# A change to a kernel

A Trainium2 kernel in Tile. Each change is traced through the code before it is run; then its result is given, and at the end why.

## The inputs

From the reference program:

~~~python
D_MODEL = 1024
BATCH = 1
SEQ = 1024
DEPTH = 1
DEC_BATCH = 8
DEC_SEQ = 1
PAST_LEN = 8192
PAGE_SIZE = 128
META = 16
CHUNK = 64
CONV_W = 4
M_HEADS = 4
M_DK = 128
M_DV = 256
G_HEADS = 8
G_DK = 128
G_DV = 128
M_QK = M_HEADS * M_DK
M_V = M_HEADS * M_DV
G_QK = G_HEADS * G_DK
G_V = G_HEADS * G_DV
D_MIX = M_V + G_V
CONV_CH = 2 * G_QK + G_V
IN_SIZES = (M_QK, M_QK, M_V, M_V, M_V, M_HEADS, M_HEADS, G_QK, G_QK, G_V, G_V, G_HEADS, G_HEADS)
IN_COLS = sum(IN_SIZES)
IN_SPLITS = tuple(int(s) for s in np.cumsum(IN_SIZES)[:-1])
EPS = 1e-6
kernel_name = "hymba_mlstm_gdn_decoder_step"
_drawn_inputs = setup_inputs
def setup_inputs(seed: int = 0) -> dict:
    key = jax.random.key(seed)
    ks = jax.random.split(key, 20)
    nrm = jax.random.normal
    dt = jnp.exp(jax.random.uniform(ks[17], (DEPTH, G_HEADS), minval=np.log(1e-3), maxval=np.log(1e-1)))
    return {
        "x_prompt": nrm(ks[0], (BATCH, SEQ, D_MODEL), jnp.float32),
        "x_sample": nrm(ks[1], (DEC_BATCH, DEC_SEQ, D_MODEL), jnp.float32),
        "state_mlstm_C": 0.1 * nrm(ks[2], (DEPTH, DEC_BATCH, M_HEADS, M_DK, M_DV), jnp.float32),
        "state_mlstm_n": 0.5 * nrm(ks[3], (DEPTH, DEC_BATCH, M_HEADS, M_DK), jnp.float32),
        "state_mlstm_m": 0.5 * nrm(ks[4], (DEPTH, DEC_BATCH, M_HEADS), jnp.float32),
        "state_gdn_S": 0.1 * nrm(ks[5], (DEPTH, DEC_BATCH, G_HEADS, G_DK, G_DV), jnp.float32),
        "state_gdn_conv": nrm(ks[6], (DEPTH, DEC_BATCH, CONV_W - 1, CONV_CH), jnp.float32),
        "meta_tokens": nrm(ks[7], (META, D_MODEL), jnp.float32),
        "norm_w": 1.0 + 0.05 * nrm(ks[8], (DEPTH, D_MODEL), jnp.float32),
        "w_in": nrm(ks[9], (DEPTH, D_MODEL, IN_COLS), jnp.float32) * D_MODEL ** -0.5,
        "b_igate": -2.0 + 0.1 * nrm(ks[10], (DEPTH, M_HEADS), jnp.float32),
        "b_fgate": 3.0 + 0.5 * nrm(ks[11], (DEPTH, M_HEADS), jnp.float32),
        "w_mlstm_norm": 1.0 + 0.05 * nrm(ks[12], (DEPTH, M_V), jnp.float32),
        "conv_w": nrm(ks[13], (DEPTH, CONV_W, CONV_CH), jnp.float32) * CONV_W ** -0.5,
        "a_log": jnp.log(jax.random.uniform(ks[14], (DEPTH, G_HEADS), minval=1.0, maxval=16.0)),
        "dt_bias": dt + jnp.log(-jnp.expm1(-dt)),
        "w_gdn_norm": 1.0 + 0.05 * nrm(ks[15], (DEPTH, G_DV), jnp.float32),
        "w_out": nrm(ks[16], (DEPTH, D_MIX, D_MODEL), jnp.float32) * D_MIX ** -0.5,
        "final_norm_w": 1.0 + 0.05 * nrm(ks[18], (D_MODEL,), jnp.float32),
    }
def setup_inputs(seed=0):
    import zlib
    import numpy as np
    out = dict(_drawn_inputs(seed))
    spreads = {}
    factors = {'w_mlstm_norm': 5.292, 'w_gdn_norm': 2.735}
    for name, (base, spread) in spreads.items():
        noise = np.random.default_rng([zlib.crc32(name.encode()), seed]).standard_normal(out[name].shape)
        drawn = base * np.exp(spread * noise) if base else spread * noise
        out[name] = __import__('jax').numpy.asarray(drawn.astype(out[name].dtype))
    for name, factor in factors.items():
        out[name] = (out[name] * factor).astype(out[name].dtype)
    return out
~~~

## The kernel

This version passes the check below. Parts that the changes do not touch are left out, as marked.

~~~python
from bisect import bisect_right
from contextlib import ExitStack
import numpy as np
import concourse.bacc as bacc
import concourse.bass as bass
import concourse.tile as tile
from concourse import mybir
from concourse._compat import with_exitstack
from concourse.bass_utils import run_bass_kernel_spmd
F32 = mybir.dt.float32
F32R = mybir.dt.float32r
I32 = mybir.dt.int32
# ... lines 13 to 15 left out
DRAM = bass.MemoryType.DRAM
P = 128
D = 1024
KT = D // P
META = 16
SEQ = 1024
NS = 8
TP = META + SEQ
NT = TP + NS
MH, GH = 4, 8
# ... lines 26 to 48 left out
class Plan:
# ... lines 50 to 53 left out
        self.done, self.place, self.read = {}, {}, {}
# ... lines 55 to 64 left out
    def split(self, t, size, old=None):
        pitch = t.ap[0][0] if old is not None else 1 << 40
        self.parts[t.tensor.name] = pitch, size
        if old:
            for i in range(pitch // size + 1):
                self.read[t.tensor.name, i] = self.read.get(old, 0.0)
# ... lines 71 to 146 left out
        if any(self.key(x) in self.psum for x in (*ins, out)):
# ... lines 148 to 150 left out
        self.read[t.tensor.name] = self.old[t.tensor.name] = self.read.get(old, 0.0) + self.LAT
# ... lines 152 to 159 left out
    def room(self, tag, bufs):
        names = self.banks.get(tag)
        return self.last.get(names[-bufs], (0.0, ""))[0] + self.LAT if names else 0.0
    def add(self, gen, wait=0.45):
        self.threads.append([gen, 0.0, wait])
# ... lines 165 to 207 left out
class Ring:
    def __init__(self, plan, make, bufs):
        self.plan, self.make, self.idle, self.names = plan, make, list(range(bufs)), {}
    def can(self, k=1):
        return len(self.idle) >= k
    def get(self, *args):
        i = self.idle.pop(0)
        t = self.make(i, *args)
        self.old, self.names[i] = self.names.get(i), t.tensor.name
        self.plan.follow(t, self.old)
        return i, t
    def free(self, i):
        self.idle.append(i)
# ... lines 221 to 223 left out
ISPLIT = (8, 10, 12)
RISE = (4, 6, 3)
# ... lines 226 to 231 stand in the diff
        t += [QG + P * h, KG + P * h, VG + P * h]
    for h in range(MH):
# ... lines 234 to 238 left out
def chunk(c):
    return (0, META) if c == 0 else (META + P * (c - 1), P)
@with_exitstack
def hymba_kernel(ctx: ExitStack, tc: tile.TileContext, a: dict, o: dict):
    nc = tc.nc
    plan = Plan()
    dve, act, pool, pe = (
        Engine(plan, n, e) for n, e in (("dve", nc.vector), ("act", nc.scalar), ("pool", nc.gpsimd), ("pe", nc.tensor)))
    sp = Engine(plan, "sp", nc.sync)
    ctx.enter_context(tc.manual_schedule())
    cp = ctx.enter_context(tc.tile_pool(name="cp", bufs=1))
    dr = ctx.enter_context(tc.tile_pool(name="dr", bufs=1, space=DRAM))
    ps = ctx.enter_context(tc.tile_pool(name="ps", bufs=4, space=PSUM))
# ... lines 252 to 256 left out
    def room(tag):
        return plan.room(tag, BANKS[tag])
    def pst(name):
        return bank("s", name)
    def pst2(name):
        return bank("k", name)
    ident = cp.tile([P, P], F32, name="ident")
# ... lines 264 to 277 left out
    wp = ctx.enter_context(tc.tile_pool(name="wp", bufs=2))
    wrs = []
    def load_w(src, name, wr=None):
# ... lines 281 to 286 left out
        def split(ks, part, eng=dve):
            if not hl:
                hl.extend(wp.tile([P, KT, P], F32R, tag=f"w{i}", name=f"w{i}{name}") for i in "hl")
            wh, wl = hl
            if part == 0:
                act.copy(wh[:, ks], wr[:, ks])
            else:
                eng.tensor_tensor(out=wl[:, ks], in0=wr[:, ks], in1=wh[:, ks].bitcast(F32), op=ALU.subtract)
# ... lines 295 to 302 left out
    def project(name, block, b, hl, evac, need=None, end=None, apart=False):
        (c0, n), (wh, wl) = block, hl
        ks = [i for i in range(NCH) if chunk(i)[0] < c0 + n and sum(chunk(i)) > c0]
        yield lambda: all(("xc", i) in done for i in ks)
        yield max(xdone[i] for i in ks)
# ... lines 308 to 317 left out
    def flush():
        while ready():
            need, evac, end = evacq.pop(0)
# ... lines 321 to 324 left out
    def late_evacs():
        while not (("x",) in done and not evacq):
            yield lambda: ready() or ("x",) in done and not evacq
            flush()
# ... lines 329 to 341 left out
    gp = ctx.enter_context(tc.tile_pool(name="gp", bufs=1))
# ... lines 343 to 356 left out
    wk = ctx.enter_context(tc.tile_pool(name="wk", bufs=2))
    ebuf = []
    for i in range(2):
        ebuf.append(gp.tile([P, 8, P], F32, name=f"ebuf{i}"))
    db = gp.tile([P, 8, P], F32, name="db")
    wa = gp.tile([P, 4, P], F32, name="wa")
    wb = gp.tile([P, 4, P], F32, name="wb")
    hst = gp.tile([P, GH + MH, 8], F32, name="hst")
    rsg = [(gp.tile([P, 1, 8], F32, name=f"rsm{h}"), 0) for h in range(MH)]
    rsg += [(gp.tile([P, GH, 8], F32, name="rsg"), h) for h in range(1)]
    rsg += [(rsg[MH][0], h) for h in range(1, GH)]
    rst = gp.tile([P, GH, 8], F32, name="rst")
# ... lines 369 to 371 left out
    h_d = dr.tile([2 * MH + GH, P, D], F32, name="h_d")
    hs = gp.tile([P, 16, NS], F32, name="hs")
    def w(tag, shape, name, bufs=2):
# ... lines 375 to 381 left out
        return Ring(plan, lambda i, shape, name, dt=F32: wk.tile([P] + shape, dt, tag=tags[i], name=name, bufs=1), bufs)
    r_cr = ring("cr", 6)
    r_kq, r_v, r_gm, r_N = ring("kq", 3), ring("v", 4), ring("gm", 3), ring("N", 2)
    done = set()
    def has(*key):
        return lambda: key in done
# ... lines 388 to 450 left out
        for _ in range(n):
# ... lines 452 to 492 left out
        for part, eng in ((0, act), (1, dve)):
# ... lines 494 to 605 left out
        C = gtile("C", [NCH, 16])
# ... lines 607 to 699 left out
    convs, tails = [], []
# ... lines 701 to 735 left out
    def in_turn(queue):
        for _ in range(3 * 3 * GH + 2 * (len(BLOCKS_FIRST) - len(BLOCKS_ALL))):
            yield lambda: queue
            yield from queue.pop(0)
    def gdn_jobs(h):
        tiles = []
# ... lines 742 to 747 left out
        for part in (1, 2, 0):
# ... lines 749 to 755 left out
        for c0, c1 in ((0, 3), (3, 6), (6, 9)):
# ... lines 757 to 764 left out
    hd = {}
# ... lines 766 to 769 left out
        hd[h] = dict(gm=gm, gi=gi)
# ... lines 771 to 773 left out
        gm, kq = hd[h]["gm"], hd[h, "P"][0]
        ni, N = r_N.get([NCH, P], f"N{h}")
        kap = w("kap", [4, NCH], f"kap{h}", bufs=4)
        hd[h].update(N=N, ni=ni, kap=kap)
# ... lines 778 to 815 left out
        hd[h].update(nd=nd, ed=ed)
# ... lines 817 to 874 left out
        for k, (rows, pt) in enumerate(pairs("W", n_, second, db, first, 32)):
# ... lines 876 to 878 left out
        for k, (rows, pt) in enumerate(pairs("E1", wa_, at, eb, second, 0)):
# ... lines 880 to 897 left out
    def gdn_chain(h):
        yield lambda: ("M", h) in done and ("P", h, 0) in done
        q_ = hd[h]
        (kq, v, ki, vi), gm, kap, em0, eb = hd[h, "P"], q_["gm"], q_["kap"], q_["em0"], ebuf[h % 2]
# ... lines 902 to 904 left out
        def prepare(c):
            c0, T = chunk(c)
            kc, qc = kq[:, 0, c0 : c0 + T], kq[:, 1, c0 : c0 + T]
            tp, sk, pm = pst(f"tp{h}_{c}"), None, None
# ... lines 909 to 925 left out
        for c in range(NCH):
            c0, T = chunk(c)
            kc, qc = kq[:, 0, c0 : c0 + T], kq[:, 1, c0 : c0 + T]
            kt, vt, pm, tp, sk = pre.pop(c)
# ... lines 930 to 972 left out
    srow = gp.tile([P, 4 * P], F32, name="srow")
# ... lines 974 to 976 left out
    def query_squares(h):
        q = hd[h, "P"][0][:, 1, META:TP]
        for i in range(4):
            yield "act"
            sq, turned = srow[:, 0 : 2 * P], srow[:, 2 * P : 4 * P]
# ... lines 982 to 984 left out
            dve.transpose(turned, sq)
            dve.tensor_reduce(squares[:, h, 8 * i : 8 * i + 8], turned.rearrange("p (b d) -> p b d", d=32), mybir.AxisListType.X, ALU.add)
        done.add(("Q", h))
    def query_norms():
        yield squares
        yield room("k")
        pt = pst2("qsum")
        pe.matmul(pt[:, 0 : 32 * GH], fold, squares.rearrange("p h b -> p (h b)"), start=True, stop=True)
        yield pt
        for r in range(4):
# ... lines 995 to 1003 stand in the diff
            blocks = o_.rearrange("p (c b j) -> p b c j", c=8, b=4)[:, b]
# ... lines 1005 to 1013 stand in the diff
            ki, kq = hd["m", h][0]
            plan.join(kq)
            yield hst
            rs = rsg[h][0][:, 0]
            pool.tensor_tensor(out=rs, in0=hst[:, h, :], in1=mhalf, op=ALU.pow)
            yield rs
            for c in range(8):
                yield "act"
                o_ = kq[:, :, META + P * c : META + P * c + P]
# ... lines 1023 to 1041 stand in the diff
        sp.dma_start(cs, a["s_conv"])
        yield cs
        act.copy(cn[:, :, :, 0:2], cs[:, :, :, 1:3])
        act.copy(cn[:, :, :, 2], usam)
        sp.dma_start(o["s_conv"], cn)
        u = w("sx", [3, 24, NS], "su", bufs=1)
        cwv = cw.rearrange("p (j t) -> p j t", t=4)
        def tap(t):
# ... lines 1050 to 1055 stand in the diff
        r_gm.free(gi1)
# ... lines 1057 to 1062 stand in the diff
        dve.tensor_tensor(out=sqs[:, 2], in0=k, in1=q, op=ALU.mult)
        yield sqs
        yield room("k")
        pt = pst2("ssum")
        pe.matmul(pt[:, 0 : 3 * 64], ones, sqs[:, 0:3].rearrange("p a h b -> p (a h b)"), start=True, stop=True)
# ... lines 1068 to 1074 stand in the diff
        dve.tensor_tensor(out=kn[:, :, 1], in0=q, in1=r[:, 3], op=ALU.mult)
        knf = kn.rearrange("p h i b -> p (h i b)")
# ... lines 1077 to 1079 left out
        eg = sgb[:, :, 20:28].rearrange("p b h -> p h b")
        vb_d = dr.tile([64, P], F32, name="vb_d")
# ... lines 1082 to 1093 stand in the diff
            at = pst2(f"sA{h}")
            for i in range(2):
                for b in range(NS):
                    g, j = divmod(b, 4)
                    g = P * (g + 2 * i)
                    pe.matmul(at[32 * j : 32 * j + 32, g : g + P], knf[:, 16 * h : 16 * h + 32], sb[i][:, b, :], start=True, stop=True)
            for i in range(2):
                pool.tensor_tensor(out=sb[i], in0=sb[i], in1=eg[:, h + i].unsqueeze(2).to_broadcast([P, NS, P]), op=ALU.mult)
            yield at
            for i in range(2):
                act.copy(srow[:, 256 * i : 256 * i + 256], at[:, 256 * i : 256 * i + 256])
            yield srow
            yield room("k")
            turned = pst2(f"sT{h}")
# ... lines 1108 to 1110 left out
            for i in range(2):
                hi = h + i
# ... lines 1113 to 1120 left out
                dve.tensor_tensor(out=sn[:, 4, hi], in0=sn[:, 4, hi], in1=sn[:, 5, hi], op=ALU.add)
            yield sn
            yield room("k")
            vp = pst2(f"svt{h}")
            pe.transpose(vp[0 : 2 * NS, 0:P], sn[:, 3, h : h + 2].rearrange("p h b -> p (h b)"), ident)
            vsb = wk.tile([2 * NS, P], F32, tag="vsb", name=f"vsb{h}")
            act.copy(vsb, vp[0 : 2 * NS, 0:P])
            sp.dma_start(vb_d[8 * h : 8 * h + 16], vsb)
            for i in range(2):
                sp.dma_start(vbs[i], vb_d[8 * (h + i) : 8 * (h + i) + 8].partition_broadcast(P))
            for i in range(2):
                hi, s_, vb = h + i, sb[i], vbs[i]
                yield s_
                yield vb
                for b in range(NS):
# ... lines 1136 to 1149 stand in the diff
        yield sn, 2.5
# ... lines 1151 to 1168 stand in the diff
            sc = MDK ** -0.5 if part == 1 else 1.0
            def evac(pt, c0, n):
                m = min(c0 + n, TP) - c0
                act.activation(d[:, c0 : c0 + m], pt[:, 0:m], AF.Copy, scale=sc)
# ... lines 1173 to 1187 stand in the diff
        gi, ew = r_gm.get([NCH, P], f"mgm{h}")
        ni, wq = r_N.get([NCH, P], f"mwq{h}")
        sp.dma_start(ew, rows_d[1, NCH * (8 + h) : NCH * (9 + h)].partition_broadcast(P))
# ... lines 1191 to 1202 left out
        yield has("mQ", h)
        kq = hd["m", h][0][1]
        yield kq
        qt = wq[:, 1:NCH, :].rearrange("p c t -> p (c t)")
        for c in range(0, SEQ, 512):
            pool.tensor_tensor(out=qt[:, c : c + 512], in0=qt[:, c : c + 512], in1=kq[:, 1, META + c : META + c + 512], op=ALU.mult)
# ... lines 1209 to 1218 stand in the diff
        def prepare(c):
            c0, T = chunk(c)
# ... lines 1221 to 1235 stand in the diff
                dve.tensor_tensor(out=pm, in0=up[:, 3 * P : 4 * P], in1=ew[:, c, :], op=ALU.mult)
            pre[c] = kt, va, pm, up
# ... lines 1238 to 1241 left out
        for c in range(NCH):
            T = chunk(c)[1]
            kt, va, pm, up = pre.pop(c)
            pe.matmul(up[:, 0:257], kt[0:T], va[0:T, 0:257], start=True, stop=True)
            if c > 0:
                nm = pst(f"mnm{h}_{c}")
                pe.matmul(nm[:, 0:257], wq[:, c, :], Cc[:, 0:257], start=True, stop=False)
                pe.matmul(nm[:, 0:257], pm, va[:, 0:257], start=False, stop=True)
            Cn = w("C", [258], f"C{h}_{c}")
# ... lines 1251 to 1289 left out
    def mlstm_sample():
# ... lines 1291 to 1294 left out
        decb = sgb[:, :, 0:4].rearrange("p b h -> p h b")
# ... lines 1296 to 1302 left out
        pt = pst2("msum")
# ... lines 1304 to 1306 left out
        dve.tensor_tensor(out=t[:, 3], in0=p2[:, 1], in1=decb, op=ALU.mult)
# ... lines 1308 to 1311 left out
        kw = t[:, 5]
        dve.tensor_tensor(out=kw, in0=k, in1=wsb, op=ALU.mult)
        dve.tensor_tensor(out=t[:, 6], in0=n0, in1=decb, op=ALU.mult)
# ... lines 1315 to 1336 stand in the diff
            qt = pst2(f"mqc{h}")
            for i in range(2):
                for b in range(NS):
                    g, j = divmod(b, 4)
                    g = P * (g + 2 * i)
# ... lines 1342 to 1386 stand in the diff
    NO = SEQ + NS
    HALF = SEQ // 2
# ... lines 1389 to 1392 left out
    y_d = dr.tile([GH, P, SEQ], F32, name="y_d")
    s_d = dr.tile([GH, P, HALF], F32, name="s_d")
    c_d = dr.tile([GH, P, 5, HALF], F32, name="c_d")
    for t, size in ((y_d, P * SEQ), (s_d, P * HALF), (c_d, 5 * P * HALF)):
        plan.split(t, size)
    slots = {}
    def slot(k):
        if k not in slots:
            r, n = (r_kq, 2) if k < 6 else (r_N, 1)
# ... lines 1402 to 1407 left out
    def gate(kt_, wcol):
# ... lines 1409 to 1414 left out
        hi, ht = r_gm.get([8, P], f"ht{kt_}")
# ... lines 1416 to 1427 left out
        for a_ in range(4):
            yield "dve"
            to = y[:, 0:SEQ].rearrange("p (c a i) -> p a c i", c=8, a=4)[:, a_]
# ... lines 1431 to 1464 left out
    def silu_evac(name, g, to=None):
        def evac(pt, c0, n):
            d = slice(c0 - META, c0 - META + n)
            ti, th = r_cr.get([354], f"th{name}_{c0}")
# ... lines 1469 to 1475 left out
    def z_job(h):
        def store(i, g, d):
            yield g
            if d.stop == NO:
                act.activation(gs[:, 8 + h, :], g[:, SEQ - d.start :], AF.Copy, scale=wgh)
                d = slice(d.start, SEQ)
                done.add(("z", h))
            sp.dma_start(g_d[h][:, d], g[:, 0 : d.stop - d.start])
            r_cr.free(i)
        def evac(pt, c0, n):
            i, g = r_cr.get([354], f"z{h}_{c0}")
# ... lines 1487 to 1489 left out
            plan.add(store(i, g, slice(c0 - META, c0 - META + n)))
        return dict(
            src=a["wt"][40 + h], name=f"z{h}", blocks=BLOCKS_GATE, need=r_cr.can, cond=None, evac=lambda: evac, end=None)
    def head_norms():
# ... lines 1494 to 1503 stand in the diff
            yield plan.read[t.tensor.name]
            sp.dma_start(t, o_d[h])
            yield rsg[MH + h][0]
            yield t
            for c in range(8):
# ... lines 1509 to 1516 stand in the diff
    def gate_jobs():
        def tile_(key, name):
            hd[key] = r_v.get([NO], name)
            return hd[key][1]
        for j in range(2 * MH):
            def evac_o(j=j):
                to = tile_(("to", j), f"to{j}")
                plan.add(gate(j, wmq[:, j : j + 1]))
                def evac(pt, c0, n):
                    d = slice(c0 - META, c0 - META + n)
                    act.activation(to[:, d], pt[:, 0:n], AF.Tanh, scale=0.5)
                return evac
            def end_z(j=j):
                r_v.free(hd["to", j][0])
                done.add(("zm", j))
            yield dict(src=a["wt"][48 + 2 * j], name=f"o{j}", blocks=BLOCKS_GATE, cond=r_v.can, evac=evac_o, end=None)
            yield dict(
                src=a["wt"][49 + 2 * j], name=f"zm{j}", blocks=BLOCKS_GATE, need=r_cr.can, cond=r_v.can,
                evac=lambda j=j: silu_evac(f"zm{j}", tile_(("mg", j), f"mg{j}"), hd["to", j][1]), end=end_z)
    ADD, SUB = ALU.add, ALU.subtract
    PRODUCTS = (
# ... lines 1538 to 1547 left out
    fwb = db.rearrange("p a b -> p (a b)")
    junk = wa.rearrange("p a b -> p (a b)")
# ... lines 1550 to 1569 stand in the diff
            plan.split(t, D, old.tensor.name)
            plan.war.add(t.tensor.name)
            region.extend(t[:, D * i : D * i + D] for i in range(8))
        done.add(("region",))
        yield from region[0:10]
    def weight_loads():
        where = places()
        for q in [((r, 1), i) for i in range(NI) for r in range(2)] + [((r, 0), i) for r in range(2) for i in range(NI)]:
            for t in where:
                if hasattr(t, "tensor"):
                    break
                yield t
            (r, c), i = q
            if c == 0:
                yield has("used", r, (2 - r) * i)
            raw[q] = t.rearrange("p (k c) -> p k c", k=2)
            sp.dma_start(raw[q], a["wo"][r, c, i])
            if len(raw) % 2 == 0:
                yield None
        done.add(("raw",))
    def pair(n):
        if n < DEEP:
            pairs.append([wp.tile([P, D], F32R, tag=f"w{i}", name=f"ow{i}{n}") if n < 2 else r_v.get([D], f"ow{i}{n}", F32R)[1] for i in "hl"])
            plan.war.update(t.tensor.name for t in pairs[n])
        return [t.rearrange("p (k c) -> p k c", k=2) for t in pairs[n % DEEP]]
    def right_sums():
        n, users = 0, []
        for p, ((b1, b2, op), _) in enumerate(PRODUCTS):
            for i in range(NI):
                yield lambda: (b1, i) in raw and (b2 is None or (b2, i) in raw)
                if b2 is None:
                    sources[n] = raw[b1, i]
                else:
# ... lines 1603 to 1610 stand in the diff
                        pool.tensor_tensor(out=src, in0=raw[b1, i], in1=raw[b2, i], op=op)
                    for k in range(2 if p >= 4 else 0):
                        yield "dve"
                        dve.tensor_tensor(out=src[:, k], in0=raw[b1, i][:, k], in1=raw[b2, i][:, k], op=op)
                    sources[n] = src
                    users.append(n)
                n += 1
    def right_splits():
        for n in range(NP * NI):
            yield lambda: n in sources
            yield has("item", n - (2 if n < 2 else DEEP))
            if n == 2:
                yield has("x")
                yield lambda: r_v.can(2)
            yield sources[n]
            wh, wl = pair(n)
            for k in range(2):
                act.copy(wh[:, k], sources[n][:, k])
            for k in range(2):
                dve.tensor_tensor(out=wl[:, k], in0=sources[n][:, k], in1=wh[:, k].bitcast(F32), op=ALU.subtract)
            right[n] = wh, wl
    def left_loads():
        for p in range(1, NP):
            t, c = LEFT[p]
            for k in range(8):
                yield lambda: ("used", p - 1, k) in done and (p == 1 or ("y", k) in done)
                sp.dma_start(slots[k][1].bitcast(F32), t[k] if c is None else t[k, :, c])
                done.add(("left", p, k))
    def left_splits():
        for p in range(1, NP):
            for k in range(8):
                yield has("left", p, k)
                high, low = slots[k]
                yield low
                yield "act"
                act.copy(high, low.bitcast(F32))
                yield high
                yield "dve"
                dve.tensor_tensor(out=low, in0=low.bitcast(F32), in1=high.bitcast(F32), op=ALU.subtract)
                done.add(("parts", p, k))
    def out_products():
        for p in range(NP):
# ... lines 1653 to 1657 left out
            for k, t in steps:
# ... lines 1659 to 1661 left out
                yield wl
                yield has("parts", p, k) if p else lambda: ("y", 8 + k) in done
# ... lines 1664 to 1671 stand in the diff
                    banks.append(bank(tag, f"op{p}_{t}"))
                for x, (l, r) in enumerate(((0, wh), (0, wl), (1, wh))):
# ... lines 1674 to 1678 left out
                if k == 7:
                    plan.add(drain(p, t, banks[t]))
                yield None
    def drain(p, t, pt):
        to = PRODUCTS[p][1]
        yield lambda: all(("xr", c, h, t) in done for c, h, _ in to) and (p == 0 or ("drain", p - 1, t) in done)
        for c, h, op in to:
# ... lines 1686 to 1688 left out
        done.add(("drain", p, t))
# ... lines 1690 to 1693 left out
        part = x_[:, HALF * h : HALF * h + HALF]
# ... lines 1695 to 1698 left out
        act.activation(junk, part, AF.Square, accum_out=st[:, last : last + 1])
# ... lines 1700 to 1730 left out
    def residual():
        yield has("region")
        for h in (1, 0):
            for t in range(4):
                yield has("used", 2 - h, t - (t > 1) if h else t)
                for c in range(2):
                    if h:
                        n = 2 * t + c
                        if n < 3:
                            x_ = region[(10, 11, 14)[n]]
                        else:
                            r = r_v if n < 5 else r_gm
                            yield lambda: len(pairs) == DEEP and r.can() and (n < 5 or ("y", 7) in done)
                            x_ = r.get([D], f"xr{c}_{t}")[1]
                            plan.split(x_, HALF, r.old)
                        xr[c, t] = x_
                    q0, hs_ = HALF * c + P * t, slice(HALF * h, HALF * h + HALF)
                    sp.dma_start(xr[c, t][:, hs_], a["x_p"][q0 : q0 + P, hs_])
                    done.add(("xr", c, h, t))
        xs_ = region[15][0:NS]
        sp.dma_start(xs_, a["x_s"])
        xr["s"] = xs_
        yield has("product", 3)
        sp.dma_start(fwb, a["final_w"].partition_broadcast(P))
        done.add(("fw",))
    def sample_rows():
# ... lines 1757 to 1761 left out
        yield lambda: "s" in xr and ("drain", 1, 3) in done
# ... lines 1763 to 1765 left out
        for h in range(2):
# ... lines 1767 to 1774 left out
            for j in range(4):
                part = x_[:, HALF * h : HALF * h + HALF]
# ... lines 1777 to 1790 left out
    def filler():
# ... lines 1792 to 1799 left out
        def loads(force=False):
            def split(j):
                if j not in whole or force or j == 0:
                    return j in whole
                low = loaded[j][0][1].tensor.name
                return pieces[0] >= whole[j] + 2 and plan.clock["pe"] >= plan.done[low][0] + LOADW
# ... lines 1806 to 1848 left out
    def chains():
        for h in range(GH):
            yield from gdn_chain(h)
        for h in range(MH):
            yield from mlstm_chain(h)
    def weights():
        for h in range(MH):
            yield from mlstm_weights(h)
    def samples():
        yield from gdn_sample()
        yield from mlstm_sample()
    def each(step):
        for h in range(GH):
            yield from step(h)
    plan.add(x_first())
    for i in range(5, NCH):
        plan.add(x_prep(i))
# ... lines 1866 to 1872 stand in the diff
_OUTS = {
    "y_p": (SEQ, D), "y_s": (NS, D), "p_C": (MH, P, 256), "p_n": (P, MH), "p_m": (1, MH), "p_S": (GH, P, P),
    "p_conv": (P, 24, 3), "s_C": (MH, 2, P, NS, P), "s_n": (P, MH, NS), "s_m": (NS, MH), "s_S": (GH, P, NS, P),
    "s_conv": (P, 24, NS, 3),
}
def layouts(inp):
# ... lines 1879 to 1881 left out
    def wtile(c0):
        return w_in[:, c0 : c0 + P].reshape(KT, P, P).transpose(1, 0, 2)
# ... lines 1884 to 1934 left out
~~~

## The check

Each version is built for the chip and then run in the instruction-level simulator with its race detector on. The run must end, and the outputs must be finite and agree with the reference within bounds. A version can fail by a data race, a semaphore race, a deadlock, NaN or inf, wrong values, a read of memory that it has not written, or a refusal by the build. The simulator fills memory that was never written with NaN and refuses most reads of bytes that still belong to an earlier tile. Tile gives a tile its slot at its first write; tiles of one tag take their slots in the order in which the code first writes them, while other ready work may be reordered; a deadlock over slots is found when the kernel is built. The race detector takes semaphore waits and drains, with what follows from them, as order. Queue order serves between TensorE's matmuls and transposes, except in the row-tile case below; on another engine it does not order a compute instruction's write after an earlier compute instruction's read, whatever the distance. It also counts as data races, when nothing orders them, two engines on one PSUM bank and 32-partition quadrant, reads included; two matmuls from different row tiles of one tiling mode into one bank and quadrant; and two Pool instructions in which different Q7 cores both read or both write the same 16 partitions, the cores being counted from each operand's start partition. A wait on an engine's compute instruction covers its earlier compute instructions. Most reads of SBUF or PSUM bytes last written under another tensor's name are refused, padding included.

## Change 1, to the kernel above

~~~diff
--- before.py
+++ after.py
@@ -226,6 +226,7 @@
 MERGE = 0.5
 SAMPLE = 1.5
 ZS = (1, 2, 2, 1, 0, 1, 1, 0)
+ORDERS = ((2, 3, 0, 1), (0, 1, 2, 3), (2, 3, 0, 1), (2, 3, 0, 1))
 def weight_tiles():
     t = []
     for h in range(GH):
@@ -995,9 +996,10 @@
             rows = slice(32 * r, 32 * r + 32)
             part = pt[rows, 0 : 32 * GH].rearrange("p (h c r) -> p h c r", h=GH, r=4)[:, :, :, r]
             dve.scalar_tensor_tensor(out=hst[rows, MH : MH + GH, :], in0=part, scalar=EPS * MDK, in1=hst[rows, MH : MH + GH, :], op0=ALU.mult, op1=ALU.add)
-    def store(k, o_):
+    def store(place, o_):
         yield r_gm.can
-        ti, turn = r_gm.get([D], f"turn{k}")
+        turns[0] += 1
+        ti, turn = r_gm.get([D], f"turn{turns[0]}")
         yield plan.read[turn.tensor.name]
         for b in range(4):
             yield "dve"
@@ -1005,9 +1007,9 @@
             dve.transpose(turn[:, 256 * b : 256 * b + 256].rearrange("p (c i) -> p c i", c=8), blocks)
         yield turn
         for a_ in range(4):
-            sp.dma_start(h_d[k].rearrange("(b j) (a x) -> a j b x", b=4, a=4)[a_], turn[32 * a_ : 32 * a_ + 32].rearrange("p (b x) -> p b x", b=4))
+            sp.dma_start(place.rearrange("(b j) (a x) -> a j b x", b=4, a=4)[a_], turn[32 * a_ : 32 * a_ + 32].rearrange("p (b x) -> p b x", b=4))
         r_gm.free(ti)
-        done.add(("H", k))
+    turns = [0]
     def stores():
         for h in range(MH):
             yield has("mC", h)
@@ -1023,19 +1025,28 @@
                 act.activation(o_, o_, AF.Copy, scale=rs[:, c : c + 1])
             yield kq
             for i in range(2):
-                yield from store(2 * h + i, kq[:, i, META:TP])
+                yield from store(h_d[2 * h + i], kq[:, i, META:TP])
+                done.add(("H", 2 * h + i))
             r_kq.free(ki)
     def rsqrt_wide(y, x, t):
         dve.tensor_scalar(y.bitcast(I32), x.bitcast(I32), -0.5, float(0x5F3759DF), op0=ALU.mult, op1=ALU.add)
         for _ in range(3):
+            yield "dve"
             dve.tensor_tensor(out=t, in0=y, in1=y, op=ALU.mult)
             dve.tensor_tensor(out=t, in0=t, in1=x, op=ALU.mult)
+            yield "dve"
             dve.tensor_scalar(t, t, -0.5, 1.5, op0=ALU.mult, op1=ALU.add)
             dve.tensor_tensor(out=y, in0=y, in1=t, op=ALU.mult)
+    def exchange(t, to, source, key):
+        yield t, 0.3
+        sp.dma_start(to, t)
+        if source is not None:
+            yield plan.read[t.tensor.name]
+            sp.dma_start(t, source)
+        done.add(key)
     def gdn_sample():
-        yield has("C", GH - 1)
+        yield lambda: ("I", GH - 1) in done and ("P", GH - 1, 0) in done and r_gm.can(2)
         sp.dma_start(o["p_conv"], pcv)
-        yield lambda: r_gm.can(2)
         gi0, cs = r_gm.get([24 * NS * 3], "scs")
         gi1, cn = r_gm.get([24 * NS * 3], "scn")
         cs, cn = (x.rearrange("p (j b t) -> p j b t", j=24, b=NS) for x in (cs, cn))
@@ -1050,6 +1061,7 @@
             return cwv[:, :, t : t + 1].to_broadcast([P, 24, NS])
         dve.tensor_tensor(out=u[:, 0], in0=cs[:, :, :, 0], in1=tap(0), op=ALU.mult)
         for t, src in ((1, cs[:, :, :, 1]), (2, cs[:, :, :, 2]), (3, usam)):
+            yield "dve"
             dve.tensor_tensor(out=u[:, 1], in0=src, in1=tap(t), op=ALU.mult)
             dve.tensor_tensor(out=u[:, 0], in0=u[:, 0], in1=u[:, 1], op=ALU.add)
         r_gm.free(gi0)
@@ -1057,6 +1069,7 @@
         act.activation(u[:, 1], u[:, 0], AF.Tanh, scale=0.5)
         dve.scalar_tensor_tensor(out=u[:, 2], in0=u[:, 1], scalar=1.0, in1=u[:, 0], op0=ALU.add, op1=ALU.mult)
         q, k, vv = (u[:, 2, 8 * i : 8 * i + 8, :] for i in range(3))
+        yield lambda: ("M", GH - 1) in done and ("C", GH - 2) in done
         sqs = wa.rearrange("p a b -> p (a b)")[:, 0:384].rearrange("p (a h b) -> p a h b", a=6, h=8)
         dve.tensor_tensor(out=sqs[:, 0], in0=k, in1=k, op=ALU.mult)
         dve.tensor_tensor(out=sqs[:, 1], in0=q, in1=q, op=ALU.mult)
@@ -1068,7 +1081,7 @@
         pt3 = pt[:, 0:192].rearrange("p (a h b) -> p a h b", a=3, h=8)
         r = wb.rearrange("p a b -> p (a b)")[:, 0:384].rearrange("p (a h b) -> p a h b", a=6, h=8)
         dve.tensor_scalar(r[:, 0:2], pt3[:, 0:2], 4 * EPS, None, op0=ALU.add)
-        rsqrt_wide(r[:, 2:4], r[:, 0:2], r[:, 4:6])
+        yield from rsqrt_wide(r[:, 2:4], r[:, 0:2], r[:, 4:6])
         dve.tensor_scalar(r[:, 3], r[:, 3], MDK ** -0.5, None, op0=ALU.mult)
         kn = w("skn", [8, 2, NS], "skn", bufs=1)
         dve.tensor_tensor(out=kn[:, :, 0], in0=k, in1=r[:, 2], op=ALU.mult)
@@ -1082,12 +1095,14 @@
         sn = sqs
         sb = (db, ebuf[0])
         for i in range(2):
+            yield plan.read[sb[i].tensor.name]
             sp.dma_start(sb[i], a["s_S"][i])
-        yield r_gm.can
+        yield lambda: ("C", GH - 1) in done and r_gm.can()
         gi, vb = r_gm.get([NS, P], "svb")
         yield plan.read[vb.tensor.name]
         vbs = ebuf[1], vb
         for h in range(0, GH, 2):
+            yield lambda: h == 0 or ("sS", h) in done and ("sS", h + 1) in done
             for x in (*sb, kn):
                 yield x
             yield room("k")
@@ -1136,14 +1151,7 @@
                     if b % 2 == 0:
                         yield "dve"
                     dve.scalar_tensor_tensor(out=s_[:, b], in0=vb[:, b], scalar=kn[:, hi, 0, b : b + 1], in1=s_[:, b], op0=ALU.mult, op1=ALU.add)
-                yield s_, 0.3
-                sp.dma_start(o["s_S"][hi], s_)
-            if h + 2 < GH:
-                yield plan.read[sb[0].tensor.name]
-                sp.dma_start(sb[0], a["s_S"][h + 2])
-            if h + 2 < GH:
-                yield plan.read[sb[1].tensor.name]
-                sp.dma_start(sb[1], a["s_S"][h + 3])
+                plan.add(exchange(s_, o["s_S"][hi], a["s_S"][hi + 2] if hi + 2 < GH else None, ("sS", hi + 2)))
         r_gm.free(gi)
         op_ = sn[:, 4]
         dve.tensor_tensor(out=sn[:, 0], in0=op_, in1=op_, op=ALU.mult)
@@ -1151,18 +1159,17 @@
         pt2 = pst2("sosum")
         pe.matmul(pt2[:, 0:64], ones, sn[:, 0].rearrange("p h b -> p (h b)"), start=True, stop=True)
         dve.tensor_scalar(sn[:, 1], pt2[:, 0:64].rearrange("p (h b) -> p h b", h=8), 1.0 / P, EPS, op0=ALU.mult, op1=ALU.add)
-        rsqrt_wide(sn[:, 2], sn[:, 1], sn[:, 0])
+        yield from rsqrt_wide(sn[:, 2], sn[:, 1], sn[:, 0])
         dve.tensor_tensor(out=hs[:, 8:16, :], in0=op_, in1=sn[:, 2], op=ALU.mult)
     msam = gp.tile([P, 4, MH, NS], F32, name="msam")
     def mlstm_jobs(h):
-        tiles = []
+        tiles = hd["m", h] = {}
         def dst(part):
-            if not tiles:
-                tiles.append(r_kq.get([2, TP], f"mkq{h}"))
             if part > 1:
-                tiles.append(r_v.get([TP], f"mv{h}_{part}"))
-                return tiles[-1][1]
-            hd["m", h] = tiles
+                tiles[part] = r_v.get([TP], f"mv{h}_{part}")
+                return tiles[part][1]
+            if 0 not in tiles:
+                tiles[0] = r_kq.get([2, TP], f"mkq{h}")
             return tiles[0][1][:, 1 - part, :]
         def evac_(part):
             d = dst(part)
@@ -1173,15 +1180,32 @@
                 if m < n:
                     act.activation(msam[:, part, h, :], pt[:, m:n], AF.Copy, scale=sc)
             return evac
-        for part in range(4):
+        order = ORDERS[h]
+        def end(part):
+            if part > 1:
+                plan.add(values(h, part))
+            elif part == 0:
+                done.add(("mQ", h))
+            if part == order[-1]:
+                done.add(("mP", h))
+        for n, part in enumerate(order):
             yield dict(
                 src=a["wt"][24 + 4 * h + part], name=f"m{h}_{part}", blocks=BLOCKS_ALL if part else BLOCKS_GATE,
-                cond=r_kq.can if part == 0 else r_v.can if part > 1 else None,
-                evac=lambda part=part: evac_(part),
-                end=(lambda: done.add(("mP", h))) if part == 3 else (lambda: done.add(("mQ", h))) if part == 0 else None)
+                cond=r_v.can if part > 1 else r_kq.can if not {0, 1} & set(order[:n]) else None,
+                evac=lambda part=part: evac_(part), end=lambda part=part: end(part))
+    def values(h, part):
+        v = hd["m", h][part][1]
+        yield v
+        place = v_d[2 * h + part - 2]
+        yield from store(place, v[:, META:TP])
+        yield place, 0.5
+        sp.dma_start(v[:, META:TP], place)
+        done.add(("mV", h, part))
+    v_d = dr.tile([2 * MH, P, D], F32, name="v_d")
+    plan.split(v_d, P * D)
     vas = [gp.tile([P, 258], F32, name=f"va{i}") for i in range(2)]
     def mlstm_weights(h):
-        yield lambda: ("mgates",) in done and ("I", GH - 1) in done
+        yield lambda: ("mgates",) in done and ("I" if h == 0 else "C", GH - 1) in done
         if h == 0:
             r_gm.idle += [3, 4]
         yield lambda: r_gm.can() and r_N.can()
@@ -1209,10 +1233,11 @@
         done.add(("mW", h))
         hd["w", h] = gi, ew, ni, wq
     def mlstm_chain(h):
-        yield lambda: ("mP", h) in done and ("mW", h) in done
-        (ki, kq), (v0i, v0), (v1i, v1) = hd["m", h]
+        yield lambda: all(k in done for k in (("mP", h), ("mW", h), ("mV", h, 2), ("mV", h, 3)))
+        (ki, kq), (v0i, v0), (v1i, v1) = (hd["m", h][k] for k in (0, 2, 3))
         gi, ew, ni, wq = hd["w", h]
-        yield v1
+        yield v0, 0.5
+        yield v1, 0.5
         yield wq
         plan.split(kq, P)
         pre = {}
@@ -1221,15 +1246,21 @@
             kc, qc = kq[:, 0, c0 : c0 + T], kq[:, 1, c0 : c0 + T]
             tp = pst(f"mtp{h}_{c}")
             pe.transpose(tp[0:T, 0:P], kc, ident)
-            for i, v_ in enumerate((v0, v1)):
-                pe.transpose(tp[0:T, P + P * i : 2 * P + P * i], v_[:, c0 : c0 + T], ident)
+            if c == 0:
+                for i, v_ in enumerate((v0, v1)):
+                    pe.transpose(tp[0:T, P + P * i : 2 * P + P * i], v_[:, c0 : c0 + T], ident)
             up = pst(f"mup{h}_{c}")
             if c > 0:
                 pe.matmul(up[:, 3 * P : 4 * P], kc, qc, start=True, stop=True)
             kt = w("kt", [P], f"mkt{h}_{c}")
             act.activation(kt[0:T], tp[0:T, 0:P], AF.Copy, scale=ws[0:T, c, h : h + 1])
             va = vas[c % 2]
-            act.copy(va[0:T, 0:256], tp[0:T, P : 3 * P])
+            if c == 0:
+                act.copy(va[0:T, 0:256], tp[0:T, P : 3 * P])
+            else:
+                for i, v_ in enumerate((v0, v1)):
+                    rows = v_[:, META:TP].rearrange("p (a c i) -> p c a i", a=4, c=8)[:, c - 1]
+                    act.copy(va[:, P * i : P * i + P].rearrange("p (a i) -> p a i", a=4), rows)
             pm = None
             if c > 0:
                 pm = w("pm", [P], f"mpm{h}_{c}")
@@ -1315,22 +1346,26 @@
         dve.tensor_tensor(out=t[:, 6], in0=t[:, 6], in1=kw, op=ALU.add)
         sp.dma_start(o["s_n"], t[:, 6])
         qf = q.rearrange("p h b -> p (h b)")
-        vb_d = dr.tile([MH, 2, NS, P], F32, name="mvb_d")
+        vb_d = dr.tile([2, MH, NS, P], F32, name="mvb_d")
         num = t[:, 8:10]
-        sb = (db, ebuf[0])
+        yield room("k")
+        vp = pst2("mvt")
+        pe.transpose(vp[0:64, 0:P], msam[:, 2:4].rearrange("p i h b -> p (i h b)"), ident)
+        vsb = wk.tile([64, P], F32, tag="vsb", name="mvsb")
+        act.copy(vsb, vp[0:64, 0:P])
+        sp.dma_start(vb_d.rearrange("i h b v -> (i h b) v"), vsb)
+        sb, vb = (db, ebuf[0]), ebuf[1]
+        def load_values(n):
+            if n:
+                yield plan.read[vb.tensor.name]
+            sp.dma_start(vb, vb_d[n % 2, n // 2].partition_broadcast(P))
+            done.add(("sv", n))
         for i in range(2):
             sp.dma_start(sb[i], a["s_C"][0, i])
+            done.add(("sC", 0, i))
+        plan.add(load_values(0))
         for h in range(MH):
-            yield room("k")
-            vp = pst2(f"mvt{h}")
-            vsb = wk.tile([2 * NS, P], F32, tag="vsb", name=f"mvsb{h}")
-            for i in range(2):
-                pe.transpose(vp[0:NS, P * i : P * i + P], msam[:, 2 + i, h], ident)
-            act.copy(vsb[0:NS], vp[0:NS, 0:P])
-            sp.dma_start(vb_d[h, 0], vsb[0:NS])
-            vsb = wk.tile([2 * NS, P], F32, tag="vsb", name=f"mvsc{h}")
-            act.copy(vsb[0:NS], vp[0:NS, P : 2 * P])
-            sp.dma_start(vb_d[h, 1], vsb[0:NS])
+            yield lambda: ("sC", h, 0) in done and ("sC", h, 1) in done
             for x in sb:
                 yield x
             yield room("k")
@@ -1342,45 +1377,41 @@
                     pe.matmul(qt[32 * j : 32 * j + 32, g : g + P], qf, sb[i][:, b, :], start=True, stop=True)
             for i in range(2):
                 pool.tensor_tensor(out=sb[i], in0=sb[i], in1=decb[:, h].unsqueeze(2).to_broadcast([P, NS, P]), op=ALU.mult)
-            vb = ebuf[1]
-            sp.dma_start(vb, vb_d[h, 0].partition_broadcast(P))
             yield qt
             for i in range(2):
                 act.copy(srow[:, 256 * i : 256 * i + 256], qt[:, 256 * i : 256 * i + 256])
-            yield srow
+            for i in range(2):
+                s_, n = sb[i], 2 * h + i
+                yield has("sv", n)
+                yield s_
+                yield vb
+                for b in range(NS):
+                    if b % 2 == 0:
+                        yield "dve"
+                    dve.scalar_tensor_tensor(out=s_[:, b], in0=vb[:, b], scalar=kw[:, h, b : b + 1], in1=s_[:, b], op0=ALU.mult, op1=ALU.add)
+                if n < 2 * MH - 1:
+                    plan.add(load_values(n + 1))
+                plan.add(exchange(s_, o["s_C"][h, i], a["s_C"][h + 1, i] if h + 1 < MH else None, ("sC", h + 1, i)))
             yield room("k")
             turned = pst2(f"mqT{h}")
             for g in range(4):
                 pe.transpose(turned[:, P * g : P * g + P], srow[:, P * g : P * g + P], ident)
             yield turned
             for i in range(2):
-                s_ = sb[i]
                 qc = turned[:, 256 * i + 8 * h : 256 * i + 8 * h + 33 * NS - 32 : 33]
                 dve.tensor_tensor(out=num[:, i, h], in0=qc, in1=decb[:, h], op=ALU.mult)
                 dve.tensor_tensor(out=t[:, 7, h], in0=t[:, 2, h], in1=msam[:, 2 + i, h], op=ALU.mult)
                 dve.tensor_tensor(out=num[:, i, h], in0=num[:, i, h], in1=t[:, 7, h], op=ALU.add)
-                yield s_
-                yield vb
-                for b in range(NS):
-                    if b % 2 == 0:
-                        yield "dve"
-                    dve.scalar_tensor_tensor(out=s_[:, b], in0=vb[:, b], scalar=kw[:, h, b : b + 1], in1=s_[:, b], op0=ALU.mult, op1=ALU.add)
-                yield s_, 0.3
-                if i == 0:
-                    sp.dma_start(vb, vb_d[h, 1].partition_broadcast(P))
-                sp.dma_start(o["s_C"][h, i], s_)
-            for i in range(2 if h + 1 < MH else 0):
-                yield plan.read[sb[i].tensor.name]
-                sp.dma_start(sb[i], a["s_C"][h + 1, i])
         dve.tensor_tensor(out=t[:, 10:12], in0=num, in1=num, op=ALU.mult)
         yield t
         ms = pst2("mms")
         for i in range(2):
             pe.matmul(ms[:, 0:32], ones, t[:, 10 + i].rearrange("p h b -> p (h b)"), start=i == 0, stop=i == 1)
+        done.add(("sums",))
         dve.tensor_scalar(t[:, 4], t[:, 4], EPS, None, op0=ALU.mult)
         dve.scalar_tensor_tensor(
             out=t[:, 4], in0=ms[:, 0:32].rearrange("p (h b) -> p h b", h=MH), scalar=1.0 / 256, in1=t[:, 4], op0=ALU.mult, op1=ALU.add)
-        rsqrt_wide(t[:, 12], t[:, 4], t[:, 13])
+        yield from rsqrt_wide(t[:, 12], t[:, 4], t[:, 13])
         for i in range(2):
             dve.tensor_tensor(out=hs[:, i : 8 : 2, :], in0=num[:, i], in1=t[:, 12], op=ALU.mult)
         done.add(("samples",))
@@ -1494,10 +1525,10 @@
         yield lambda: all(("C", h) in done for h in range(GH))
         yield from query_norms()
         yield hst
-        rsqrt_wide(rsg[MH][0], hst[:, MH : MH + GH], rst)
+        yield from rsqrt_wide(rsg[MH][0], hst[:, MH : MH + GH], rst)
         for h in range(GH):
             done.add(("rs", MH + h))
-    def turns():
+    def gdn_rows():
         for h in range(GH):
             yield lambda: ("rs", MH + h) in done and ("I", GH - 1) in done and r_gm.can()
             ti, t = r_gm.get([8, P], f"o{h}")
@@ -1509,8 +1540,9 @@
                 yield "act"
                 act.activation(t[:, c], t[:, c], AF.Copy, scale=rsg[MH + h][0][:, rsg[MH + h][1], c : c + 1])
             yield t
-            yield from store(8 + h, t.rearrange("p c t -> p (c t)"))
+            yield from store(h_d[8 + h], t.rearrange("p c t -> p (c t)"))
             r_gm.free(ti)
+            done.add(("H", 8 + h))
     def gdn_gates():
         for h in range(GH):
             yield from gate(8 + h, wgh)
@@ -1550,20 +1582,21 @@
     raw, right, sources, xr, region, pairs = {}, {}, {}, {}, [], []
     DEEP = 3
     def places():
-        yield has("samples")
-        for e in ebuf:
-            yield e.rearrange("p a b -> p (a b)")
         for i in range(2):
             yield has("split", i)
             t = wp.tile([P, 2 * HALF], F32, tag="wr", name=f"wout{i}")
             plan.read[t.tensor.name] = plan.read.get(wrs[-2], 0.0)
             wrs.append(t.tensor.name)
+            yield plan.read[t.tensor.name]
             yield t
         yield lambda: all(("y", k) in done for k in (5, *range(8, 16))) and r_gm.can(2)
         for i in range(2):
             t = r_gm.get([D], f"wout{2 + i}")[1]
             yield plan.read[t.tensor.name]
             yield t
+        yield has("samples")
+        for e in ebuf:
+            yield e.rearrange("p a b -> p (a b)")
         yield has("x")
         for tag, old in (("xh", xht), ("xl", xlt)):
             t = xp.tile([P, 32 * 264], F32, tag=tag, name=f"region{tag}")
@@ -1603,8 +1636,7 @@
                     yield raw[b1, i]
                     yield raw[b2, i]
                     yield lambda: n < 1 or users[-1 if n < 2 else -2] in right
-                    if n == 2:
-                        yield has("region")
+                    yield has("sC", MH, 0) if n < 2 else has("region") if n == 2 else None
                     t = fwb if n < 2 else region[12 + len(users) % 2]
                     src = t.rearrange("p (k c) -> p k c", k=2)
                     if p < 4:
@@ -1664,8 +1696,7 @@
                 yield slots[k][1]
                 if k == 0:
                     tag = "s" if p % 2 else "k" if t < 2 else "pj"
-                    if p > 1:
-                        yield has("drain", p - 2, t)
+                    yield has("drain", p - 2, t) if p > 1 else has("sums")
                     if p == 3:
                         yield has("ops")
                     yield room(tag)
@@ -1866,7 +1897,7 @@
     plan.add(gates())
     plan.add(settings())
     plan.add(chains(), 0.3)
-    for t in (late_evacs(), each(gdn_merge), each(gdn_inverse), each(gdn_prep), each(gdn_decay), in_turn(tails), in_turn(convs), head_norms(), stores(), weights(), turns(), gdn_gates(), weight_loads(), right_sums(), right_splits(), left_loads(), left_splits(), residual(), sample_rows()):
+    for t in (late_evacs(), each(gdn_merge), each(gdn_inverse), each(gdn_prep), each(gdn_decay), in_turn(tails), in_turn(convs), head_norms(), stores(), weights(), gdn_rows(), gdn_gates(), weight_loads(), right_sums(), right_splits(), left_loads(), left_splits(), residual(), sample_rows()):
         plan.add(t)
     plan.add(samples(), SAMPLE)
     plan.run(filler())
~~~

### Trace

1. Hunks in order.
 - `ORDERS` is a new constant.
 - `store` takes a DRAM place, and names come from `turns[0]`. `stores` and `gdn_rows` set `("H", k)` themselves.
 - `rsqrt_wide` becomes a generator.
 - `exchange` is new: store a tile, refill it, set a key.
 - `gdn_sample` starts before `("C", 7)`, with waits added before `wa`, `sb` and `ebuf[1]`.
 - `mlstm_jobs` has an order per head, and `tiles` is a dict.
 - `values` and `v_d` turn v through DRAM. `mlstm_chain` takes v rows from there for c > 0.
 - `mlstm_weights` waits for `("C", 7)` when h > 0.
 - `mlstm_sample` uses one 64-row transpose, `load_values` and `exchange`.
 - `places`, `right_sums` and `out_products` have moved or added waits.

2. `store` layout. With `blocks` = `o_` as (c b j) at b, and 32x32 block transposes, `turn[32a+j, 256b+32c+i] = o_[32a+i, 128c+32b+j]`. The DMA puts that at `place[32b+j, 256a+32c+i]`. Hence place[t, 256a+32c+i] = o_[32a+i, 128c+t].

3. Does the chain read this layout back rightly? `v_[:, META:TP].rearrange("p (a c i) -> p c a i", a=4, c=8)[:, c - 1]` gives at (t, a, i) column 256a+32(c-1)+i, which is dim 32a+i at time META+128(c-1)+t. `chunk(c)` starts at META+128(c-1). For c=1 that is column 32i-blocks 0, 256, 512, 768; for c=8, 224, 480, 736, 992. `va` receives dim 32a+i at column P*i_v+32a+i. Correct. At c=0 columns 0 to 15 are not overwritten by `sp.dma_start(v[:, META:TP], place)`, so the PE transposes still apply with T=16.

4. For c > 0 `tp` columns 128 to 383 are never written. Are they read? `kt` reads `tp[0:T, 0:P]` only, and the `va` copy from `tp` is under `c == 0`. No NaN enters. `va` column 256 is written elsewhere and the change leaves it alone.

5. v_d bytes. Each head and part owns index 2h+part-2, 0 to 7, of 128x1024. Four DMAs cover a=0..3, all 1024 columns, before `yield place, 0.5` and the read back; Tile tracks the DRAM dependency and the semaphore, which matters because the Trainium skill's DMA page says a later DMA on the same queue is not ordered after an earlier write. The read back is also a write after the DVE transposes' reads of v, which Tile orders.

6. `mlstm_jobs`. Head 0, order (2,3,0,1): n=0 part 2 cond `r_v.can`; part 3 the same; part 0 has no {0,1} before it, so `r_kq.can`; part 1 cond None and `tiles[0]` exists. Head 1, order (0,1,2,3): part 0 takes kq. `mP` is set at part 1 or part 3 respectively. Users: `hd["m", h][0]` in `stores` and `hd["m", h][0][1]` in the weights both index key 0, which is the kq pair; both wait on `mC` or `mQ` first. The chain waits on `mV` for 2 and 3, each set after the refill is emitted.

7. Does any caller of `rsqrt_wide` still call it plainly, emitting nothing? Printed callers are `r[:, 2:4]`, `sn[:, 2]`, `t[:, 12]` and `rsg[MH][0]`; all four say `yield from`. During the new yields the scratch is `wb`, `sn` (in `wa`), `t` and `rst`. `wa` and `wb` are taken after `("M", GH - 1)`; whether chain 7 uses them lies in lines left out.

8. Early `gdn_sample`. `db` is a merge buffer, free after M of head 7. `ebuf[0]` belongs to even heads through `ebuf[h % 2]`, free after `("C", 6)`. `ebuf[1]` belongs to head 7, and its first write comes after `("C", GH - 1)`. `srow` is first written after that too. `cs` and `cn` need two of `r_gm`; could that starve? `mlstm_weights` at h=0 adds slots 3 and 4 under the same `("I", 7)`, and takes one. Heads 5, 6 and 7 hold at most three more, and chains 5 and 6 free their own without the sample thread. No cycle shows.

9. `exchange` in the GDN loop. Head hi=0 stores `db` and loads s_S[2], key ("sS", 2); hi=1 gives ("sS", 3). h=2 waits for both, so loads are emitted before the matmuls. hi=6 and 7 have source None. Could `mlstm_sample` emit its load of `s_C[0, i]` into `db` or `ebuf[0]` before the last store is emitted? The sample thread must pass `yield sn, 2.5`, a matmul, the DVE yields of the second `rsqrt_wide`, then the `mlstm_sample` preamble and `room("k")`. `sn`'s square sits after the last update on the same DVE queue, so `yield s_, 0.3` is met sooner. No key enforces this; it rests on the planner's times, which are left out.

10. mLSTM sample. `msam[:, 2:4]` as (i h b) is 64 columns; out `vp[0:64, 0:P]`; `vsb` is [64, 128] in tag `vsb`, the same 512 bytes per partition as before. `vb_d` as (i h b) matches, and n=2h+i reads `[n % 2, n // 2]`: n=0 gives (0,0), n=3 gives (1,1), n=7 gives (1,3). `load_values(n+1)` is added after the eight reads of `vb` are emitted, and n+1 waits `has("sv", n+1)` before `yield vb`. `exchange` sets ("sC", h+1, i), and the next h waits on both.

11. `srow` now stays live across the updates before the PE transposes. Its other printed writer is `query_squares`, whose heads feed the norms well before this; Tile syncs the ACT copies to the PE. The removed `yield srow` was only planning.

12. `("sums",)` is set before two DVE instructions that read `ms`. Could the output products take that bank first? No yield stands between `done.add` and those reads, so both are emitted before another thread resumes. The release includes them.

13. `places`. `wr` slots come before `samples`; each waits its `split`. Two `r_gm` are then kept for good, leaving three. `ebuf` still waits for `samples`; the last `ebuf[0]` store waits only for its updates, which precede `t` on DVE. `db` as `fwb` waits on ("sC", MH, 0), set after that store is emitted. `yield None` for n > 2 is a form already used elsewhere. `turns` as a list no longer meets a function, since that one is `gdn_rows`.

14. Forecast: layouts, indices and keys agree. The riskiest new access is the load of `s_C[0, i]` over a buffer whose store a separate thread emits, closed by the DVE order of `yield sn, 2.5` behind `yield s_, 0.3` rather than by a key. Next is r_gm starvation, for which no cycle was found. A pass is likely.

Verdict before the run: it passes the check (chance of passing: 77 in 100).

### Result

The version passed the check.

## Why change 1 passed

A near version deadlocked:

~~~text
DeadlockException: Deadlock detected!
Tile mms_13144 (needed by I-13145, InstMatmult from kernel.py::43) is waiting for a slot of tag 'k' of pool 'ps' (bufs=2); all of that tag's slots are held by op0_0_13090, op0_1_13100.
If the tiles on a line above must be live at the same time, raise bufs= for their tag or give some of them another tag.
  line 1964, in kernel: build(nc, {k: v.shape for k, v in arrays.items()})
  line 1959, in build: with tile.TileContext(nc, schedule_with_timeline_sim=True) as tc:
~~~

From that version to this one (the hunks that bear on the fault; 8 others are left out):

~~~diff
--- before.py
+++ after.py
@@ -1410,4 +1408,5 @@
         for i in range(2):
             pe.matmul(ms[:, 0:32], ones, t[:, 10 + i].rearrange("p h b -> p (h b)"), start=i == 0, stop=i == 1)
+        done.add(("sums",))
         dve.tensor_scalar(t[:, 4], t[:, 4], EPS, None, op0=ALU.mult)
         dve.scalar_tensor_tensor(
@@ -1698,6 +1697,5 @@
                 if k == 0:
                     tag = "s" if p % 2 else "k" if t < 2 else "pj"
-                    if p > 1:
-                        yield has("drain", p - 2, t)
+                    yield has("drain", p - 2, t) if p > 1 else has("sums")
                     if p == 3:
                         yield has("ops")
~~~

The easiest place to break is tag `k` of pool `ps`, which has two buffers. The sample thread allocates `ms = pst2("mms")` from it. `out_products` gives tag `k` to p = 0, t = 0 and 1, and each of those banks stays live through k = 7 and its drain.

`places` hands out `ebuf` only after `yield has("samples")`, and `done.add(("samples",))` comes after the sums are read. So first-product work opened early likely needs weights that come only after `mms`. `PRODUCTS` and `NI` are left out, so that part of the cycle is not fully shown.

The near version waited only `if p > 1`, so p = 0 could open both banks first. Its message says just that: `mms_13144` waits for a slot of tag `k`, held by `op0_0_13090` and `op0_1_13100`.

This version sets `done.add(("sums",))` right after the `mms` matmuls and waits `has("drain", p - 2, t) if p > 1 else has("sums")` before taking a bank. `mms` is therefore first written before any `op0` tile. Its one reader, the `scalar_tensor_tensor`, follows without a yield, so its slot can be released.

The deciding rule, that a tile needs a free slot of its tag at its first write, comes from the message and the check's text. The near version ended at the build, so nothing of it reached a chip.

The trace in hindsight. The trace forecast a pass but did not trace the main risk. Step 12 came nearest: it asked whether output products could take the bank before the reads of `ms`, not whether they could hold both `k` slots before `mms` is first written. Step 13 noted `ebuf` waits for `samples` without joining the two.

Step 12 is false: "two DVE instructions that read `ms`"; only `scalar_tensor_tensor` reads it. Step 11 is false: "Its other printed writer is `query_squares`"; `gdn_sample` also copies into `srow`.

Steps 7, 8 and 9 rested on left-out lines or planner timing. The pass settles the `r_gm` and `exchange` doubts for this schedule only.

To carry over. When independent threads are let start earlier, check for each shared PSUM tag whether long accumulations can hold every slot before a tile that their own inputs depend on is first written, and find the key that orders the two.
